# A change to a kernel

A Trainium2 kernel in raw Bass. Each change is traced through the code before it is run; then its result is given, and at the end why.

## The inputs

From the reference program:

~~~python
D_MODEL = 1024
BATCH = 1
SEQ = 256
DEPTH = 1
ATT_Q_HEADS = 8
ATT_KV_HEADS = 2
ATT_HEAD_DIM = 64
WINDOW = 128
ATT_BLOCK = 128
GLA_HEADS = 4
GLA_DK = 64
GLA_DV = 128
GLA_GATE_RANK = 16
GLA_GATE_NORMALIZER = 16.0
GLA_CHUNK = 64
N_EXPERTS = 32
TOP_K = 4
D_EXPERT = 1024
SWIGLU_LIMIT = 7.0
SWIGLU_ALPHA = 1.702
MOE_BLOCK = 128
NORM_EPS = 1e-6
ATT_WIDTH = ATT_Q_HEADS * ATT_HEAD_DIM
ATT_KV_WIDTH = ATT_KV_HEADS * ATT_HEAD_DIM
GLA_K_WIDTH = GLA_HEADS * GLA_DK
GLA_V_WIDTH = GLA_HEADS * GLA_DV
MIX_WIDTH = ATT_WIDTH + GLA_V_WIDTH
IN_SPLITS = (ATT_WIDTH, ATT_KV_WIDTH, ATT_KV_WIDTH, GLA_K_WIDTH, GLA_K_WIDTH, GLA_V_WIDTH, GLA_V_WIDTH, GLA_GATE_RANK)
IN_WIDTH = 2 * ATT_WIDTH + 2 * ATT_KV_WIDTH + 2 * GLA_K_WIDTH + 2 * GLA_V_WIDTH + GLA_GATE_RANK - ATT_WIDTH
HEAD_DIM = 64
NSA_HEADS = 4
NSA_W = NSA_HEADS * HEAD_DIM
NSA_CMP_LEN = 32
NSA_CMP_STRIDE = 16
NSA_CMP_HIDDEN = 256
NSA_SEL_BLOCK = 64
NSA_TOPN = 16
NSA_WINDOW = 512
MOBA_HEADS = 4
BIG = 1e9
def setup_inputs(seed=0):
    out = dict(first_inputs(seed))
    for name, value in second_inputs(seed + 1).items():
        if name != "x":
            out[name + "_2"] = value
    for name, value in third_inputs(seed + 2).items():
        if name != "x":
            out[name + "_3"] = value
    return out
def setup_inputs(seed=0):
    import zlib
    import numpy as np
    out = dict(_drawn_inputs(seed))
    spreads = {}
    factors = {'g_post_mix': 2.821,
     'g_post_ffn': 5.619,
     'sinks': 3.042,
     'b_mlp1': 4.62,
     'b_mlp2': 5.574,
     'c_3': 8.0,
     'w_ada_3': 8.0,
     'b_ada_3': 8.0,
     'norm1_3': 8.0,
     'norm2_3': 8.0,
     'w_in_3': 8.0,
     'w_ret_o_3': 8.0,
     'q_norm_3': 8.0,
     'kv_norm_3': 8.0,
     'w_uq_3': 8.0,
     'w_ukv_3': 8.0,
     'w_mla_o_3': 8.0,
     'w_out_3': 8.0,
     'w_grp_3': 8.0,
     'b_grp_3': 64.0,
     'w_exp_3': 8.0,
     'b_exp_3': 64.0,
     'w1_3': 8.0,
     'w3_3': 8.0,
     'w2_3': 8.0,
     'final_norm_3': 7.933}
    for name, (base, spread) in spreads.items():
        noise = np.random.default_rng([zlib.crc32(name.encode()), seed]).standard_normal(out[name].shape)
        drawn = base * np.exp(spread * noise) if base else spread * noise
        out[name] = __import__('jax').numpy.asarray(drawn.astype(out[name].dtype))
    for name, factor in factors.items():
        out[name] = (out[name] * factor).astype(out[name].dtype)
    return out
~~~

## The kernel

This version passes the check below. Parts that the changes do not touch are left out, as marked.

~~~python
from contextlib import ExitStack
import numpy as np
import concourse.bass as bass
from concourse import mybir
F32 = mybir.dt.float32
ALU = mybir.AluOpType
ACT = mybir.ActivationFunctionType
AX = mybir.AxisListType
P = 128
S = 256
NT = S // P
D = 1024
KT = D // P
E1, F1 = 32, 1024
# ... lines 15 to 17 left out
NCMP = 15
# ... lines 19 to 23 left out
BANK = 512
# ... lines 25 to 29 left out
PASSES = E1 + TOP1 * S // C1
C3 = 32
JOBS = 4
QUADS = E3 // JOBS
# ... lines 34 to 37 left out
THROUGH, ORDER, OF_PASS = 1, 1 + E1, 1 + 2 * E1
END1 = OF_PASS + PASSES + 2
OF_CHOICE = END1
COUNT3 = OF_CHOICE + PASSES + 2
THROUGH3 = COUNT3 + 1
QUAD_OF = THROUGH3 + QUADS
WORK_COLUMNS = QUAD_OF + PASSES3 + 2
NIOTA = 96
PART = 4
# ... lines 47 to 55 stand in the diff
    ("retT", [], 4), ("reto", [2, 2], 0), ("cqT", [], 3), ("uq", [4, 4], 0), ("ukv", [8], 0),
    ("mlaT", [], 4), ("mlao", [3, 1], 0), ("mergeT", [], 4), ("out3", [3, 1], 0),
# ... lines 58 to 60 left out
    first, end, first_slab, release, product, slab = {}, {}, {}, [], 0, 0
# ... lines 62 to 68 left out
        end[name] = product
    return first, end, first_slab, release
def constants():
    p, j = np.arange(P)[:, None], np.arange(2 * P)[None, :]
    rel = p + P - j
    window = np.where((rel >= 0) & (rel < P), 0.0, NEG)
    causal = np.where(rel >= 0, 0.0, NEG)
# ... lines 76 to 118 left out
def build(nc, I, out, rel_scratch):
    first, end, first_slab, release = product_plan()
    landed = landed_plan()
    with ExitStack() as ctx:
        def sb(name, shape):
            return ctx.enter_context(nc.sbuf_tensor(name, shape, F32))
        def sem(name):
            return ctx.enter_context(nc.semaphore(name))
        ring = sb("ring", [P, SLOTS, SLAB])
        X = sb("X", [P, NT, D])
# ... lines 129 to 131 left out
        Y = HTY[:, KT * S:].rearrange("p (a d) -> p a d", a=NT)
# ... lines 133 to 138 left out
        BIAS = sb("BIAS", [P, 8, S])
        BIASC = sb("BIASC", [P, NT, 4, NCMP])
# ... lines 141 to 149 left out
        work = ctx.enter_context(nc.sbuf_tensor("work", [P, WORK_COLUMNS], mybir.dt.int32))
# ... lines 151 to 187 left out
        att_stat = [{n: stat[:, 144 + 32 * b + 4 * i:148 + 32 * b + 4 * i]
                     for i, n in enumerate(("max", "shift", "sum", "inv", "sink"))} for b in range(2)]
        relv = Y[0:8, 1, 0:BANK]
        onehot = Y[0:33, 1, BANK:2 * BANK]
        slab_landed = [sem(f"slab_landed{i}") for i in range(SLOTS + EARLY)]
        product_ready, product_free = sem("product_ready"), sem("product_free")
        rel_consts_landed, consts_landed, first_landed = sem("rel_consts_landed"), sem("consts_landed"), sem("first_landed")
        vec_landed = [sem(f"vec_landed{i}") for i in range(GVSLOTS)]
        vec_used = sem("vec_used")
        zeros_ready, zeros_again = sem("zeros_ready"), sem("zeros_again")
        rel_stored, rel_landed = sem("rel_stored"), sem("rel_landed")
        moe1_params_landed = sem("moe1_params_landed")
        block2_params_landed, tables_landed = sem("block2_params"), sem("tables")
        x_landed, stored = sem("x_landed"), sem("stored")
        dve_step, act_step = sem("dve_step"), sem("act_step")
        var_ready, std_ready = sem("var_ready"), sem("std_ready")
        cond_ready, h1_ready, loglog_ready = (sem(n) for n in ("cond_ready", "h1_ready", "loglog_ready"))
        mix_ready, h2_ready, route_shift, route_exp, gates_ready = (sem(n) for n in (
            "mix_ready", "h2_ready", "route_shift", "route_exp", "gates_ready"))
        m1 = {n: sem("m1_" + n) for n in (
            "counted", "listed", "masked", "pick", "pick_back", "gather", "slots_read", "turn_tokens", "gather_read", "back", "back_read",
# ... lines 209 to 217 stand in the diff
            "turn_read", "down", "down_read", "back", "back_read", "sum", "step")}
        m3_landed = [sem(f"m3_landed{i}") for i in range(6)]
        m3_half_used = [sem(f"m3_half_used{h}") for h in range(2)]
        out_root = sem("out_root")
        x1_ready, blocks_ready, conv_gated, conv_ready, convln_ready, keep_ready, log_ready = (sem(n) for n in (
            "x1_ready", "blocks_ready", "conv_gated", "conv_ready", "convln_ready", "keep_ready", "log_ready"))
        y2_ready, relu_ready, x2_ready, u1_ready, cq_ready, rope_ready = (sem(n) for n in (
            "y2_ready", "relu_ready", "x2_ready", "u1_ready", "cq_ready", "rope_ready"))
        ret_scores, ret_decayed, ret_out, ret_copied, ret_ready, mlarope_ready = (sem(n) for n in (
            "ret_scores", "ret_decayed", "ret_out", "ret_copied", "ret_ready", "mlarope_ready"))
        ret_gated, merge_ready, u2_ready, final_ready, mla_ready, convsilu_ready = (sem(n) for n in (
            "ret_gated", "merge_ready", "u2_ready", "final_ready", "mla_ready", "convsilu_ready"))
        att = {n: sem("att_" + n) for n in (
            "scores", "scores_read", "shift", "probs", "turned", "turned_copied", "out", "out_read", "sink")}
        lin = {n: sem("lin_" + n) for n in ("spans", "span_exp", "spans_weighed", "parts", "part_exp", "parts_weighed", "merged")}
        sS, sP, sPT = carve(6400, 4, S), carve(7424, 4, S), carve(8448, 2, 4, P)
        BIASR, BIASCR, flip = carve(6400, 8, S), carve(8448, NT, 4, NCMP), carve(8704, P)
        ada_bias = [scr[0:6 * D // P, col:col + P] for col in (6144, 5120)]
# ... lines 236 to 240 left out
        GVV, GG = carve(2304, NT, BANK), carve(3328, NT, BANK)
        GA, GZ, GL, CUM = carve(4352, S), carve(4608, 2, S), carve(5120, 2, S), carve(5632, 2, S)
# ... lines 243 to 248 stand in the diff
        PICK, PICKG = borrow(3072, NT, C1), borrow(3136, NT, STRIPS1, C1)
        GT, EPLACE, MASK = borrow(3392, NT, E1), borrow(3456, NT, E1), borrow(3520, NT, E1)
# ... lines 251 to 254 left out
        OFFSET1, WORK = borrow(3980, PASSES + 2), borrow(5440, END1)
        KEY, LAST, KEPT, SWAP = borrow(4046, E1), borrow(4078, E1), borrow(4110, E1), borrow(5440 + END1, E1)
        CHOICE, MOVED = borrow(5440 + END1 + E1, PASSES + 2), borrow(5440 + END1 + E1 + PASSES + 2, PASSES + 2)
        least, star, gap = stat[:, 141:142], stat[:, 142:143], stat[:, 143:144]
        gatesT, b2row, GTWICE = borrow(4160, P), borrow(4416, BANK), borrow(4928, NT, 2, E1)
        m1_slabs = [shaped(ring[:, j, :], (2, 2 * F1)) for j in range(3)] + [
            MOD[:, 1:5, :].rearrange("p (k m) d -> p k (m d)", k=2), shaped(HTY[:, :], (4, D)), carve(9216, 4, D)]
        flat_h = H.rearrange("p a d -> p (a d)")
        KL, KN = shaped(flat_h[:, 0:D], (len(WIDE), 2, P)), shaped(flat_h[:, D:2 * D], (len(NARROW), 2, S))
        LD = shaped(HTY[:, 0:8 * S], (2, PART, S))
        AT = shaped(flat_h[:, D:2 * D], (4, S)), shaped(HTY[:, D:D + 4 * P], (4, P))
        NP = shaped(HTY[:, 0:D], (len(NARROW) * NT, 4, P // 2))
# ... lines 267 to 277 left out
        convw = carve(2944, 2, 32)
# ... lines 279 to 328 left out
        def bias_of(u, pair):
            kind, t, grp, nk, _ = units[u]
# ... lines 331 to 338 left out
        def values_of(u, kt, h):
            kind, _, grp, _, _ = units[u]
# ... lines 341 to 346 left out
            if kind == "win":
                return VW[:, kt, :]
            if kind == "moba":
# ... lines 350 to 363 left out
        block = ctx.enter_context(nc.Block())
        def kpn(ap):
# ... lines 366 to 372 stand in the diff
            at = [0]
            def slab():
                s = at[0]
                at[0] += 1
                if s >= SLOTS + EARLY:
                    sp.wait_ge(product_ready, release[s - SLOTS - (EARLY if s < 2 * SLOTS + EARLY else 0)])
                return s
            def load(s, dst, src):
                sp.dma_start(dst, src).then_inc(slab_landed[place(s)], 16)
# ... lines 382 to 385 left out
            with nc.allow_non_contiguous_dma("short vectors"):
                for dst, src in ((cvec[:, 0, :], I["c"][0].rearrange("(p k) -> p k", k=KT)),
                                 (cvec[:, 1, :], I["c_3"][0].rearrange("(p k) -> p k", k=KT)),
                                 (ada_bias[0], I["b_ada"][0].rearrange("(n c) -> n c", c=P)), (ident[:, :], I["c_ident"])):
                    sp.dma_start(dst, src).then_inc(first_landed, 16)
            sp.dma_start(X[:, :, :], I["x"][0].rearrange("(a p) n -> p a n", p=P)).then_inc(x_landed, 16)
            def ada_view(ap):
                return ap.rearrange("(p k) n -> p k n", k=KT)
            wide = list(range(0, 6 * D + 1, BANK))
# ... lines 395 to 399 left out
            def choice(position):
                return sp.value_load(work[0:1, bass.ds(position + ORDER, 1)], min_val=0, max_val=E1 - 1)
            def expert_slab(e, j, dst=None):
                if j < 4:
                    src = I["w_mlp1"][0][e][2 * P * j:2 * P * (j + 1), :].rearrange("(p k) n -> p k n", p=P)
                    sp.dma_start(m1_slabs[j] if dst is None else dst, src).then_inc(m1_landed[j], 16)
                else:
# ... lines 407 to 421 stand in the diff
                    sp.wait_ge(m1_slab_used[j], through)
                    expert_slab(own, j)
                if begin:
                    behind = choice(e + 1)
# ... lines 426 to 431 stand in the diff
                expert_slab(1, j, m1_arrivals[j])
# ... lines 433 to 448 stand in the diff
            for kv in range(2):
                s = slab()
# ... lines 451 to 466 left out
            for grp in range(2):
# ... lines 468 to 470 left out
                for half in range(2):
                    dst = shaped(places[place(s)][:, 2304:3072], (3, 4, 64))[:, :, :, 32 * half:32 * half + 32]
# ... lines 473 to 482 left out
            def expert_slab(q, j, dst=None, landed=None):
                dst = m3_slabs[j] if dst is None else dst
                landed = m3_landed[j] if landed is None else landed
                if j < 4:
                    k0, first_expert = 2 * BANK // 2 * (j // 2), JOBS * q + 2 * (j % 2)
                    for x, w in enumerate((w1, w3e)):
                        sp.dma_start(dst[:, :, x], w[bass.ds(first_expert, 2)][:, k0:k0 + BANK, :].rearrange("e (p k) n -> p e k n", p=P))\
                            .then_inc(landed, 16)
                else:
                    sp.dma_start(dst, w2.rearrange("(q e) (p c) n -> c q p e n", e=JOBS, c=2)[j - 4][bass.ds(q, 1)].rearrange("q p e n -> (q p) e n"))                        .then_inc(landed, 16)
            def arrivals(q):
                for j in range(2):
                    sp.wait_ge(moved[j], q + E1)
                    expert_slab(q, j, m3_arrivals[j])
            def next_quad(q, begin, arrivals_first=False):
                through = sp.value_load(work[0:1, bass.ds(q + (THROUGH3 - 1), 1)], min_val=1, max_val=PASSES3)
                sp.wait_ge(m3_half_used[1], through)
# ... lines 500 to 503 left out
                sp.wait_ge(m3["down"], through)
# ... lines 505 to 508 left out
            sp.wait_ge(merge_ready, NT)
# ... lines 510 to 512 left out
            sp.wait_ge(product_ready, end["out3"])
            for j in (3, 4, 5):
                expert_slab(0, j)
            sp.wait_ge(u2_ready, NT)
            expert_slab(1, 0, m3_arrivals[0])
            sp.wait_ge(product_ready, end["route3"])
            expert_slab(1, 1, m3_arrivals[1])
            sp.wait_ge(m3["counted"], 1)
            next_quad(1, True, arrivals_first=True)
            with sp.Fori(2, QUADS - 1) as q:
                next_quad(q, True)
            next_quad(QUADS - 1, False)
            for a in range(NT):
                sp.wait_ge(final_ready, a + 1)
                sp.dma_start(out[0][P * a:P * (a + 1), :], H[:, a, :]).then_inc(stored, 16)
            sp.wait_ge(stored, 16 * NT)
        @block.gpsimd
        def _(pool):
            n = [0]
            def const(dst, src, landed=consts_landed):
                n[0] += 1
                pool.dma_start(dst, src).then_inc(landed, 16)
            def row(ap):
                return ap.partition_broadcast(P)
            def vector(v):
                if v >= GVSLOTS:
                    pool.wait_ge(vec_used, v - GVSLOTS + 1)
                name = VECTORS[v]
                src = I[name] if name == "final_norm_3" else I[name][0]
# ... lines 542 to 548 stand in the diff
                                                   (KC[:, :, :], 0.0))):
                    pool.memset(area, value).then_inc(zeros_ready, 1)
                    pool.wait_ge(zeros_ready, i + 1)
                pool.wait_ge(slab_landed[place(first_slab["in1"])], landed[first_slab["in1"]])
                vector(1)
                vector(2)
                const(window[:, :], I["c_window"])
                const(causal[:, :], I["c_causal"])
                const(diag[:, :], I["c_diag"])
                const(same[:, :], I["c_same"])
                const(heads2[:, :], I["c_heads2"])
                const(tri[:, :], I["c_tri"])
                const(iota, I["c_iota"])
                const(wr1[:, :, :], kpn(I["w_router"][0]))
                const(wr3[:, :, 0:G3], kpn(I["w_grp_3"][0]))
                const(wr3[:, :, G3:], kpn(I["w_exp_3"][0]))
                const(wgu[:, :], I["w_gla_gate_up"][0])
                const(b_gate, I["b_gla_gate"][0].rearrange("(c p) -> p c", p=P))
                const(conv_bias, I["conv_dw_b_2"][0].rearrange("(c p) -> p c", p=P))
                const(cmp_pe, I["nsa_cmp_pe_2"][0].rearrange("a (j r) d -> (r d) a j", r=2))
                const(b_router, row(I["b_router"][0]))
                const(b_route3[:, 0:G3], row(I["b_grp_3"][0]))
                const(b_route3[:, G3:], row(I["b_exp_3"][0]))
                const(qn_row, row(I["q_norm_3"][0]))
                const(kvn_row, row(I["kv_norm_3"][0]))
                const(gla_norm, row(I["g_gla_norm"][0]))
                const(sinks, row(I["sinks"][0]))
                const(conv_g, row(I["conv_ln_g_2"][0]))
                const(conv_b, row(I["conv_ln_b_2"][0]))
                const(hgrn_g, row(I["hgrn_norm_g_2"][0]))
# ... lines 579 to 584 stand in the diff
            with nc.allow_non_contiguous_dma("every sixteenth distance"):
                for t in range(NT):
# ... lines 587 to 610 stand in the diff
            for kv in range(2):
                pool.dma_start(cmp_b1[kv], I["nsa_cmp_b1_2"][0][kv:kv + 1, :]).then_inc(block2_params_landed, 16)
# ... lines 613 to 618 left out
            pool.dma_start(decay, I["c_decay"].rearrange("p (h s) -> p h s", h=4)).then_inc(tables_landed, 16)
            pool.dma_start(ropes, I["c_ropes"].rearrange("p (h s) -> p h s", h=4)).then_inc(tables_landed, 16)
# ... lines 621 to 627 stand in the diff
                through = pool.value_load(work[0:1, bass.ds(q + (THROUGH3 - 1), 1)], min_val=1, max_val=PASSES3)
                for j in range(2):
                    pool.wait_ge(m3_landed[j], 32 * q)
                    pool.wait_ge(m3_half_used[0], through)
                    pool.sem_inc(moving, 1)
                    pool.tensor_copy(m3_slabs[j], m3_arrivals[j]).then_inc(moved[j], 1)
        @block.tensor
        def _(pe):
            done = [0]
            def bank():
                if done[0] >= PBANKS:
                    pe.wait_ge(product_free, done[0] - PBANKS + 1)
                return ps[:, done[0] % PBANKS, :]
            def close(mm):
                mm.then_inc(product_ready, 1)
                done[0] += 1
            def weights(s):
                pe.wait_ge(slab_landed[place(s)], landed[s])
# ... lines 646 to 722 left out
            def queries_of(u, pair):
                kind, t, grp, _, _ = units[u]
# ... lines 725 to 728 left out
            def keys_of(u, pair):
                kind, t, grp, nk, _ = units[u]
# ... lines 731 to 733 left out
            def scores(u):
                kind, t, grp, nk, _ = units[u]
# ... lines 736 to 747 left out
            def attend(u):
                kind, t, grp, nk, width = units[u]
# ... lines 750 to 822 left out
            pe.wait_ge(first_landed, 16 * n_first)
# ... lines 824 to 831 left out
            pe.wait_ge(rel_consts_landed, 16 * n_rel)
# ... lines 833 to 836 left out
            pe.wait_ge(product_free, end["h1T"])
# ... lines 838 to 859 left out
            b = bank()
            pe.wait_ge(product_free, end["in1"])
            pe.wait_ge(consts_landed, 16 * n_consts)
# ... lines 863 to 874 stand in the diff
                if i == 2:
                    linear_products(0)
# ... lines 877 to 882 left out
            turn(H, h2_ready)
# ... lines 884 to 886 left out
            b = bank()
# ... lines 888 to 893 left out
            close(mm)
# ... lines 895 to 900 left out
            def start_sums():
                pe.wait_ge(m1["gates_read"], 1)
                pe.wait_ge(moe1_params_landed, 64)
# ... lines 904 to 927 left out
                mm.then_inc(m1["back"], 1)
            def up(n, e):
# ... lines 930 to 942 stand in the diff
                    mm.then_inc(m1_slab_used[j], 1)
                for c in range(STRIPS1):
# ... lines 945 to 953 left out
            def down(n, e, j):
                if j == 4:
                    pe.wait_ge(m1["turn_read"], n + 1)
                pe.wait_ge(m1_landed[j], 16 * e + 16)
# ... lines 958 to 965 left out
                mm.then_inc(m1_slab_used[j], 1)
            def scatter(n, last=False):
# ... lines 968 to 973 left out
                mm.then_inc(m1["sum" if last else "scatter"], 1)
# ... lines 975 to 989 left out
            pe.sem_inc(m1["scatter"], 1)
# ... lines 991 to 1007 left out
            pe.wait_ge(product_free, end["x1T"])
# ... lines 1009 to 1020 left out
            for i in range(4):
# ... lines 1022 to 1025 left out
                if i in (1, 2):
                    features([col(wi, S), col(wi, S + P)])
                if i == 3:
# ... lines 1029 to 1034 stand in the diff
                weights(s)
                w = slot(s, 16, S)
                b = bank()
                for k in range(16):
                    for c in range(2):
                        pe.matmul(b[64 * c:64 * c + NCMP, 0:P], BLOCKS[:, kv, k, :], w[:, k, P * c:P * (c + 1)], start=k == 0, stop=False)
                r = 32 * (kv + 1)
                for c in range(2):
                    mm = pe.matmul(b[64 * c:64 * c + NCMP, 0:P], ones[r:r + 1, 0:NCMP], cmp_b1[kv][:, P * c:P * (c + 1)],
                                   start=False, stop=True)
                close(mm)
            pe.wait_ge(product_free, end["cmp2"] - 3)
            b = bank()
            for kv in range(2):
                mm = pe.transpose(b[:, P * kv:P * (kv + 1)], CMID[:, kv, :], ident[:, :])
            close(mm)
            pe.wait_ge(product_free, end["cmp2"] - 2)
            b = bank()
            for half in range(2):
                mm = mm_k(b[64 * half:64 * half + 64, 0:NCMP], lambda k: cw2[:, 0, k, :], lambda k: CHID[:, 0, k, :], 2)
# ... lines 1055 to 1057 left out
            pe.wait_ge(product_free, end["cmp2"])
# ... lines 1059 to 1207 left out
            def up(n, q, h):
                if h == 0:
                    pe.wait_ge(m3["gather_read"], 2 * n + 2)
                for j in (2 * h, 2 * h + 1):
                    if j < 2:
                        pe.wait_ge(moved[j], q + (1 + E1))
# ... lines 1214 to 1221 left out
            def scatter(n, last=False):
                pe.wait_ge(m3["back_read"], n + 1)
                pe.wait_ge(m3["down_read"], n + 1)
                for a in range(NT):
# ... lines 1226 to 1228 left out
                    if last:
                        mm.then_inc(m3["sum"], 1)
# ... lines 1231 to 1270 left out
        def _(act):
# ... lines 1272 to 1278 left out
            def product():
                g = done[0]
                act.wait_ge(product_ready, g + 1)
                done[0] += 1
                return ps[:, g % PBANKS, :]
            def read(dst, src, func=ACT.Copy, **kw):
                act.activation(dst, src, func, **kw).then_inc(product_free, 1)
            def two(b, n=S):
                return b[:, 0:2 * n].rearrange("p (c n) -> p c n", c=2)
# ... lines 1288 to 1315 left out
            def attention(u0, u1, between=lambda i: None):
                for u in range(u0, u1):
                    kind, t, grp, nk, _ = units[u]
# ... lines 1319 to 1358 left out
            def log_sigmoid_part(dst, src):
                step(act.activation(dst, src, ACT.Abs))
                step(act.activation(dst, dst, ACT.Exp, scale=-1.0))
                act.activation(dst, dst, ACT.Ln, bias=1.0).then_inc(loglog_ready, 1)
            act.wait_ge(first_landed, 16 * n_first)
# ... lines 1364 to 1371 left out
            act.wait_ge(rel_consts_landed, 16 * n_rel)
            b = product()
            read(relv, b[0:8, :])
            act.wait_ge(product_free, end["rel"])
            act.dma_start(rel_scratch, relv).then_inc(rel_stored, 16)
# ... lines 1377 to 1389 left out
            act.wait_ge(consts_landed, 16 * n_consts)
            b = product()
            act.activation(GZ[:, 0, :], b[:, 0:S], ACT.Identity, bias=b_gate[:, 0:1])
# ... lines 1393 to 1401 stand in the diff
                if i == 1:
                    decays(0)
# ... lines 1404 to 1433 left out
            def outputs(n):
                act.wait_ge(m1["scatter"], n + 1)
                act.wait_ge(m1_slab_used[5], n + 1)
# ... lines 1437 to 1455 left out
            act.wait_ge(m1["sum"], 1)
# ... lines 1457 to 1461 left out
            read(convw[:, :, 0:CONVW], two(product(), 32)[:, :, 0:CONVW])
# ... lines 1463 to 1475 left out
            read(CG[:, :, :], two(product()), ACT.Sigmoid)
            read(QH[:, :, :], two(product()))
# ... lines 1478 to 1483 stand in the diff
            act.wait_ge(log_ready, 1)
            act.activation(FH[:, :, :], FH[:, :, :], ACT.Sigmoid, scale=-1.0).then_inc(keep_ready, 1)
            for kv in range(2):
                b = product()
                act.activation(CMID[0:NCMP, kv, :], b[0:NCMP, 0:P], ACT.Gelu_apprx_tanh)
                read(CMID[64:64 + NCMP, kv, :], b[64:64 + NCMP, 0:P], ACT.Gelu_apprx_tanh)
            read(CHID[:, :, :, :], product()[:, 0:2 * P].rearrange("p (a c n) -> p a c n", a=2, c=2)[:, :, :, 0:NCMP])
            b = product()
            act.activation(KC[0:64, 0, :], b[0:64, 0:NCMP], ACT.Copy)
            read(KC[64:P, 1, :], b[64:P, 0:NCMP])
            read(VC[0:NCMP, :], product()[0:NCMP, 0:64])
# ... lines 1495 to 1593 left out
            for a in range(NT):
                act.wait_ge(m3["sum"], a + 1)
# ... lines 1596 to 1599 left out
        def _(dve):
# ... lines 1601 to 1610 left out
            def vector(ahead=0):
                v = vectors[0] + ahead
                dve.wait_ge(vec_landed[v % GVSLOTS], 16 * (v // GVSLOTS + 1))
                return GV[:, v % GVSLOTS, :]
# ... lines 1615 to 1653 left out
            def add_gated_norm(src, gate, semaphore, value):
# ... lines 1655 to 1676 left out
            def shift(u):
                kind, t, grp, nk, _ = units[u]
# ... lines 1679 to 1695 left out
            def finish(u):
                kind, t, grp, nk, width = units[u]
# ... lines 1698 to 1700 left out
                    step(dve.tensor_tensor(st["sum"], st["sum"], st["sink"], ALU.add))
                else:
                    step(dve.tensor_scalar(st["sum"], st["sum"], 1e-30, None, ALU.max))
# ... lines 1704 to 1710 left out
                dst = Y[:, t, at:at + 4 * width].rearrange("p (h d) -> p h d", h=4)
# ... lines 1712 to 1797 left out
            dve.wait_ge(x_landed, 16)
# ... lines 1799 to 1801 left out
            dve.wait_ge(product_free, first["ada1a"] + 5)
            gain_scale(1)
            for a in range(NT):
                step(dve.scalar_tensor_tensor(H[:, a, :], X[:, a, :], rstd[:, a:a + 1], MOD[:, 1, :], ALU.mult, ALU.mult))
            dve.wait_ge(product_free, end["ada1a"])
            for a in range(NT):
                tell(dve.tensor_tensor(H[:, a, :], H[:, a, :], MOD[:, 0, :], ALU.add), h1_ready, a + 1)
            dve.wait_ge(consts_landed, 16 * n_consts)
            dve.wait_ge(zeros_ready, 5)
            log_sigmoid_sums(1, GZ, GL[:, :, :], CUM, 1.0 / 16.0)
            def between_windows(i):
# ... lines 1813 to 1818 left out
                if i == 2:
                    weigh_parts(0, GQ, GK)
# ... lines 1821 to 1826 stand in the diff
            gain_gate(2)
            gain_scale(4)
            for a in range(NT):
                dve.wait_ge(product_free, end["out1"] - 2 * (NT - 1 - a))
                add_gated_norm_tile(H, 2, a)
                rms_modulate_tile(X, 3, 4, h2_ready, a)
# ... lines 1833 to 1844 left out
            def pick(e, offset, n, astep):
                astep(dve.tensor_copy(gcur.unsqueeze(2), GT[:, :, bass.ds(e, 1)]))
# ... lines 1847 to 1868 left out
            through = WORK[:, THROUGH:THROUGH + E1]
# ... lines 1870 to 1892 left out
            tell(dve.tensor_copy(work[:, 0:OF_PASS], WORK[:, 0:OF_PASS]), m1["counted"], 1)
# ... lines 1894 to 1919 left out
            step(dve.tensor_scalar(OFFSET1, iota[:, 0:PASSES + 2], float(C1), None, ALU.mult))
            def expert_of(n):
                return dve.value_load(work[0:1, n + OF_CHOICE:n + OF_CHOICE + 1] if isinstance(n, int) else work[0:1, bass.ds(n + OF_CHOICE, 1)],
                                      min_val=0, max_val=E1 - 1)
            def expert_pass(n):
                own = [0]
                def astep(ins):
                    own[0] += 1
                    ins.then_inc(m1["step"], 1)
                    dve.wait_ge(m1["step"], EXPERT_STEPS * n + own[0])
# ... lines 1930 to 1933 left out
                pick(expert_of(n + 1), OFFSET1[:, n + 1:n + 2] if isinstance(n, int) else OFFSET1[:, bass.ds(n + 1, 1)], n + 1, astep)
                activation(n, astep)
                assert own[0] == EXPERT_STEPS, own[0]
            expert_pass(0)
            n_passes = dve.value_load(work[0:1, 0:1], min_val=E1, max_val=PASSES)
# ... lines 1939 to 1944 stand in the diff
            step(dve.memset(CMID, 0.0))
            kct = KCT.rearrange("p a (m q r) -> p a q m r", q=8, r=2)
            for kv in range(2):
                for r in range(2):
                    for jh in range(2):
                        hs = slice(64 * r, 64 * r + 64)
                        ins = dve.tensor_tensor(
                            BLOCKS[hs, kv, 8 * jh:8 * jh + 8, :], kct[hs, kv, :, jh:jh + NCMP, r],
                            cmp_pe[hs, kv, 8 * jh:8 * jh + 8].unsqueeze(2).to_broadcast([64, 8, NCMP]), ALU.add)
# ... lines 1954 to 1958 left out
            for c in range(2):
                step(dve.tensor_scalar(CACC[:, c, :], CA[:, c, 0:S], convw[:, c, 0:1], conv_bias[:, c:c + 1], ALU.mult, ALU.add))
            dve.wait_ge(zeros_again, 2)
            log_sigmoid_sums(2, FH, HLOG[:, :, :], HCUM, 1.0)
            def taps(i):
                each = -(-(CONVW - 1) // n_nsa)
                for k in range(1 + each * i, min(CONVW, 1 + each * (i + 1))):
                    for c in range(2):
                        ins = dve.scalar_tensor_tensor(CACC[:, c, :], CA[:, c, k:k + S], convw[:, c, k:k + 1], CACC[:, c, :],
# ... lines 1968 to 1972 left out
            def between_units(i):
# ... lines 1974 to 1982 left out
                    weigh_parts(1, QH, FH)
                if i == 4:
# ... lines 1985 to 1990 stand in the diff
            dve.wait_ge(product_free, end["ada3b"])
            for a in range(NT):
# ... lines 1993 to 1998 left out
            add_layer_norm(H, (end["out2"] - 2, end["out2"]), lambda a: dve.sem_inc(y2_ready, 1))
# ... lines 2000 to 2005 left out
            add_layer_norm(H, (end["ff2"], end["ff2"]), lambda a: rms_modulate_tile(X, 0, 1, u1_ready, a))
            dve.wait_ge(tables_landed, 32)
            for i, r in enumerate((RQ, RK)):
# ... lines 2009 to 2057 left out
            dve.sem_inc(mla_ready, 1)
# ... lines 2059 to 2077 left out
            for a in range(NT):
                own = INGROUP[:, a, 0:E3].rearrange("p (g e) -> p g e", g=G3)
# ... lines 2080 to 2121 left out
            tell(dve.tensor_copy(work[:, COUNT3:QUAD_OF], WORK3[:, 0:1 + QUADS]), m3["counted"], 1)
# ... lines 2123 to 2143 left out
            def quad_of(n):
                return dve.value_load(work[0:1, n + QUAD_OF:n + QUAD_OF + 1] if isinstance(n, int) else work[0:1, bass.ds(n + QUAD_OF, 1)],
                                      min_val=0, max_val=QUADS - 1)
            dve.wait_ge(m3["gather"], 2)
            pick(JOBS * quad_of(1), OFFSET3[:, 1:2], 1, step)
            def quad_pass(n):
                own = [0]
                def astep(ins):
                    own[0] += 1
                    ins.then_inc(m3["step"], 1)
                    dve.wait_ge(m3["step"], QUAD_STEPS * n + own[0])
# ... lines 2155 to 2188 left out
~~~

## The check

Each version is built for the chip and then run in the instruction-level simulator with its race detector on. The run must end, and the outputs must be finite and agree with the reference within bounds. A version can fail by a data race, a semaphore race, a deadlock, NaN or inf, wrong values, a read of memory that it has not written, or a refusal by the build. The simulator fills memory that was never written with NaN and refuses most reads of bytes that still belong to an earlier tile. The race detector takes semaphore waits and drains, with what follows from them, as order. Queue order serves between TensorE's matmuls and transposes, except in the row-tile case below; on another engine it does not order a compute instruction's write after an earlier compute instruction's read, whatever the distance. It also counts as data races, when nothing orders them, two engines on one PSUM bank and 32-partition quadrant, reads included; two matmuls from different row tiles of one tiling mode into one bank and quadrant; and two Pool instructions in which different Q7 cores both read or both write the same 16 partitions, the cores being counted from each operand's start partition. A wait on an engine's compute instruction covers its earlier compute instructions. Most reads of SBUF or PSUM bytes last written under another tensor's name are refused, padding included.

## Change 1, to the kernel above

~~~diff
--- before.py
+++ after.py
@@ -47,9 +47,9 @@
 WIDE, NARROW = (128, 64, 32, 16), (8, 4)
 LEVELS = WIDE + NARROW
 STAGES = [
-    ("ada1a", [2] * 4, 0), ("rel", [], 1), ("h1T", [], 4), ("in1", [2, 3, 2, 2, 2], 0), ("gate1", [], 1), ("flip", [], 5),
+    ("ada1a", [2] * 4, 0), ("rel", [], 1), ("h1T", [], 4), ("in1", [2, 3, 2, 2, 2], 0), ("gate1", [], 1),
     ("ada1b", [2] * 6, 7), ("ada1c", [2] * 2, 2), ("mix1T", [], 4), ("out1", [3, 1], 0), ("h2T", [], 4), ("route1", [], 1), ("rank1", [], 1),
-    ("x1T", [], 4), ("convw", [], 1), ("in2", [4, 3, 2, 2, 2, 2], 0), ("cmp2", [1, 1], 3), ("ada3", [2] * 6, 7), ("ada3b", [2] * 2, 3),
+    ("x1T", [], 4), ("convw", [], 1), ("in2", [4, 3, 2, 2, 2, 2], 0), ("flip", [], 5), ("cmp2", [1, 1], 3), ("ada3", [2] * 6, 7), ("ada3b", [2] * 2, 3),
     ("ada3c", [2] * 3, 1), ("ada3d", [2], 0), ("pw2", [], 1), ("mix2T", [], 4), ("out2", [3, 1], 0), ("y2T", [], 4), ("ff1", [2] * 8, 0),
     ("ff2", [1] * 8, 0),
     ("u1T", [], 4), ("in3", [2] * 10, 0), ("gates3", [2] * 4, 0),
@@ -209,9 +209,10 @@
             "up", "up_read", "glu", "sig", "hidden", "turn", "turn_read", "gates_turned", "gates_read", "down_read",
             "scatter", "sum", "sum_read", "step")}
         m1_slab_used = [sem(f"m1_slab_used{j}") for j in range(6)]
-        moved, moving = [sem(f"moved{j}") for j in range(2)], sem("moving")
+        moved, moving = [sem(f"moved{j}") for j in range(4)], sem("moving")
         early_landed = slab_landed[SLOTS:]
         m1_landed = [sem(f"m1_landed{i}") for i in range(6)]
+        m1_half_landed, x_stored = sem("m1_half_landed"), sem("x_stored")
         m1_row_landed = sem("m1_row_landed")
         m3 = {n: sem("m3_" + n) for n in (
             "counted", "listed", "masked", "pick", "pick_back", "gather", "gather_read", "sil", "hidden", "turn",
@@ -243,6 +244,8 @@
         XG, XS, GPT = carve(0, KT, C1), carve(256, S), carve(512, S)
         aT = carve(768, 2, P)
         m1_arrivals = [carve(1024 + SLAB * j, 2, 2 * F1) for j in range(2)]
+        m1_half_arrivals = [X.rearrange("p a d -> p (a d)"), BIAS.rearrange("p h s -> p (h s)")]
+        x_scratch = nc.dram_tensor("x_scratch", (S, D), F32, kind="Internal").ap().rearrange("(a p) n -> p a n", p=P)
         b1row, YS = borrow(1024, BANK), borrow(1536, BANK)
         glu, lin1, sig, aS = borrow(2048, S), borrow(2304, S), borrow(2560, S), borrow(2816, S)
         PASSED1, EMORE = borrow(1536, PASSES // 2 + 1, E1), borrow(1536, E1, S // C1)
@@ -366,7 +369,7 @@
             return ap.rearrange("(k p) n -> p k n", p=P)
         def slot(s, k, n, off=0):
             return shaped(places[place(s)][:, off:off + k * n], (k, n))
-        n_first, n_rel, n_consts = 4, 3, 24
+        n_first, n_rel, n_consts = 4, 2, 24
         first_gains = (2, 3, 0, 1)
         @block.sync
         def _(sp):
@@ -407,15 +410,18 @@
                     sp.dma_start(m1_slabs[j].rearrange("p (t k) n -> p t k n", t=2),
                                  I["w_mlp2"][0][e][BANK * (j - 4):BANK * (j - 3), :].rearrange("(t p k) n -> p t k n", t=2, p=P))\
                         .then_inc(m1_landed[j], 16)
+            def expert_half(e, k, dst, landed=None):
+                src = I["w_mlp1"][0][e][4 * P:6 * P, :].rearrange("(p k) n -> p k n", p=P)
+                landed = (m1_landed[2], m1_half_landed)[k] if landed is None else landed
+                sp.dma_start(dst, src[:, k, :]).then_inc(landed, 16)
             def expert_row(e):
                 sp.dma_start(b1row[0:P:32, :], I["b_mlp1"][0][bass.ds(e, 1), :].rearrange("e (c n) -> (e c) n", c=4))\
                     .then_inc(m1_row_landed, 16)
             def next_expert(e, begin):
                 through = sp.value_load(work[0:1, bass.ds(e + (THROUGH - 1), 1)], min_val=1, max_val=PASSES)
                 own = choice(e)
-                for j in (2, 3):
-                    sp.wait_ge(m1_slab_used[j], through)
-                    expert_slab(own, j)
+                sp.wait_ge(m1_slab_used[3], through)
+                expert_slab(own, 3)
                 sp.wait_ge(m1["up"], through)
                 expert_row(own)
                 for j in (4, 5):
@@ -426,6 +432,9 @@
                     for j in range(2):
                         sp.wait_ge(moved[j], e + 1)
                         expert_slab(behind, j, m1_arrivals[j])
+                    for k in range(2):
+                        sp.wait_ge(moved[2 + k], e + 1)
+                        expert_half(behind, k, m1_half_arrivals[k])
             sp.wait_ge(mix_ready, 1)
             expert_slab(0, 5)
             for j in range(2):
@@ -433,16 +442,23 @@
             sp.wait_ge(product_ready, end["out1"])
             for j in range(2):
                 sp.dma_start(m1_slabs[j], I["w_mlp1"][0][0][2 * P * j:2 * P * (j + 1), :].rearrange("(p k) n -> p k n", p=P)).then_inc(early_landed[j], 16)
-            expert_slab(0, 2)
+            for k in range(2):
+                expert_half(0, k, m1_slabs[2][:, k, :], early_landed[k])
             sp.wait_ge(h2_ready, NT)
             expert_slab(0, 3)
             expert_row(0)
+            sp.dma_start(x_scratch, X[:, :, :]).then_inc(x_stored, 16)
+            expert_half(1, 1, m1_half_arrivals[1])
             sp.wait_ge(product_ready, end["route1"])
             expert_slab(0, 4)
+            sp.wait_ge(x_stored, 16)
+            expert_half(1, 0, m1_half_arrivals[0])
             sp.wait_ge(m1["counted"], 1)
             with sp.Fori(1, E1 - 1) as e:
                 next_expert(e, True)
             next_expert(E1 - 1, False)
+            sp.wait_ge(moved[2], E1)
+            sp.dma_start(X[:, :, :], x_scratch).then_inc(x_landed, 16)
             n_passes = sp.value_load(work[0:1, 0:1], min_val=E1, max_val=PASSES)
             sp.wait_ge(m1["up"], n_passes)
             column_slabs(I["w_in_2"][0], [0, 512, 908, 1420, 1932, 2444, 2956])
@@ -542,7 +558,6 @@
                 pool.dma_start(GV[:, v % GVSLOTS, :], row(src)).then_inc(vec_landed[v % GVSLOTS], 16)
             with nc.allow_non_contiguous_dma("short vectors"):
                 vector(0)
-                const(flip, I["c_flip"], rel_consts_landed)
                 const(onehot, I["c_onehot"], rel_consts_landed)
                 const(tab[0:32, :], I["rel_bias_2"].rearrange("h b -> b h"), rel_consts_landed)
                 for i, (area, value) in enumerate(((tab[32:33, :], 1.0), (ones[:, :], 1.0), (BD[:, :, :, :], 0.0),
@@ -579,6 +594,31 @@
             assert n[0] == n_rel + n_consts
             pool.wait_ge(product_free, end["h1T"])
             pool.memset(KN, 0.0).then_inc(zeros_ready, 1)
+            vector(3)
+            pool.wait_ge(h2_ready, NT)
+            for a in range(NT):
+                for half in range(2):
+                    r = E1 * (2 * a + half)
+                    pool.dma_start(b2row[r:r + E1, :], I["b_mlp2"][0][:, BANK * half:BANK * (half + 1)]).then_inc(moe1_params_landed, 16)
+            for j in range(2):
+                pool.wait_ge(early_landed[j], 16 + 32)
+                pool.sem_inc(moved[j], 1)
+                pool.sem_inc(moved[2 + j], 1)
+            pool.wait_ge(m1["counted"], 1)
+            with pool.Fori(1, E1) as e:
+                through = pool.value_load(work[0:1, bass.ds(e + (THROUGH - 1), 1)], min_val=1, max_val=PASSES)
+                for j in range(2):
+                    pool.wait_ge(m1_landed[j], 16 * e)
+                    pool.wait_ge(m1_slab_used[j], through)
+                    pool.sem_inc(moving, 1)
+                    pool.tensor_copy(m1_slabs[j], m1_arrivals[j]).then_inc(moved[j], 1)
+                for k, landed_half in enumerate((m1_landed[2], m1_half_landed)):
+                    pool.wait_ge(landed_half, 16 * e)
+                    pool.wait_ge(m1_slab_used[2], through)
+                    pool.sem_inc(moving, 1)
+                    pool.tensor_copy(m1_slabs[2][:, k, :], m1_half_arrivals[k]).then_inc(moved[2 + k], 1)
+            pool.wait_ge(m1["sum"], 1)
+            pool.dma_start(flip, I["c_flip"]).then_inc(rel_landed, 16)
             pool.wait_ge(rel_stored, 16)
             rs = rel_scratch
             pool.dma_start(BIASR, bass.AP(rs.tensor, 0, [[1, P], [BANK, 8], [1, S]])).then_inc(rel_landed, 16)
@@ -587,24 +627,6 @@
                     for h in range(4):
                         pool.dma_start(BIASCR[:, t, h, :], bass.AP(rs.tensor, 159 - P * t + BANK * h, [[1, P], [16, NCMP]]))\
                             .then_inc(rel_landed, 16)
-            vector(3)
-            pool.wait_ge(h2_ready, NT)
-            for a in range(NT):
-                for half in range(2):
-                    r = E1 * (2 * a + half)
-                    pool.dma_start(b2row[r:r + E1, :], I["b_mlp2"][0][:, BANK * half:BANK * (half + 1)]).then_inc(moe1_params_landed, 16)
-            for j in range(2):
-                pool.wait_ge(early_landed[j], 16 + 16)
-                pool.sem_inc(moved[j], 1)
-            pool.wait_ge(m1["counted"], 1)
-            with pool.Fori(1, E1) as e:
-                through = pool.value_load(work[0:1, bass.ds(e + (THROUGH - 1), 1)], min_val=1, max_val=PASSES)
-                for j in range(2):
-                    pool.wait_ge(m1_landed[j], 16 * e)
-                    pool.wait_ge(m1_slab_used[j], through)
-                    pool.sem_inc(moving, 1)
-                    pool.tensor_copy(m1_slabs[j], m1_arrivals[j]).then_inc(moved[j], 1)
-            pool.wait_ge(m1["sum"], 1)
             pool.dma_start(cw2, I["nsa_cmp_w2_2"][0].rearrange("a (c p) n -> p a c n", p=P)).then_inc(block2_params_landed, 16)
             pool.dma_start(pww, kpn(I["conv_pw_w_2"][0])).then_inc(block2_params_landed, 16)
             pool.dma_start(convrow, I["conv_dw_w_2"][0]).then_inc(block2_params_landed, 16)
@@ -621,7 +643,7 @@
             for v in range(8, 11):
                 vector(v)
             for j in range(2):
-                pool.wait_ge(early_landed[j], 32 + 32)
+                pool.wait_ge(early_landed[j], 48 + 32)
                 pool.sem_inc(moved[j], 1)
             pool.wait_ge(m3["counted"], 1)
             with pool.Fori(1, QUADS) as q:
@@ -863,12 +885,6 @@
             for c in range(2):
                 mm = pe.matmul(b[:, S * c:S * (c + 1)], wgu[:, P * c:P * (c + 1)], GA[0:16, :], start=True, stop=True)
             close(mm)
-            pe.wait_ge(rel_landed, 16 * (1 + 4 * NT))
-            for i in range(4):
-                b = bank()
-                close(pe.matmul(b, flip, BIASR[:, 2 * i:2 * i + 2, :], start=True, stop=True))
-            b = bank()
-            close(pe.matmul(b[:, 0:NT * 4 * NCMP], flip, BIASCR, start=True, stop=True))
             def rest_of_modulation(i):
                 for x in range(2):
                     modulation("ada1b", 0, 4 + 2 * i + x)
@@ -930,13 +946,15 @@
                 if not (isinstance(n, int) and n == 0):
                     pe.wait_ge(m1["up_read"], n)
                 for j in range(4):
-                    if j < 2:
+                    if j < 3:
                         pe.wait_ge(moved[j], e + 1)
                     else:
                         if j == 3:
                             pe.wait_ge(m1_row_landed, 16 * e + 16)
                         pe.wait_ge(m1_landed[j], 16 * e + 16)
                     for i in range(2):
+                        if 2 * j + i == 5:
+                            pe.wait_ge(moved[3], e + 1)
                         for c in range(STRIPS1):
                             mm = pe.matmul(ps[C1 * c:C1 * (c + 1), 0, :], XG[:, 2 * j + i, :],
                                            m1_slabs[j][:, i, BANK * c:BANK * (c + 1)], start=j + i == 0, stop=False)
@@ -1029,6 +1047,12 @@
                     tokens(lambda k: wi[:, k, 0:S], S)
                 if i in (0, 3):
                     tokens(lambda k: wi[:, k, S:2 * S], S)
+            pe.wait_ge(rel_landed, 16 * (2 + 4 * NT))
+            for i in range(4):
+                b = bank()
+                close(pe.matmul(b, flip, BIASR[:, 2 * i:2 * i + 2, :], start=True, stop=True))
+            b = bank()
+            close(pe.matmul(b[:, 0:NT * 4 * NCMP], flip, BIASCR, start=True, stop=True))
             pe.wait_ge(blocks_ready, 1)
             for kv in range(2):
                 s = first_slab["cmp2"] + kv
@@ -1393,9 +1417,6 @@
             read(GZ[:, 1, :], b[:, S:2 * S], ACT.Identity, bias=b_gate[:, 1:2])
             act.wait_ge(product_free, end["gate1"])
             log_sigmoid_part(GL[:, :, :], GZ[:, :, :])
-            for i in range(4):
-                read(BIAS[:, 2 * i:2 * i + 2, :], two(product()))
-            read(BIASC[:, :, :, :].rearrange("p t h n -> p (t h n)"), product()[:, 0:NT * 4 * NCMP])
             def rest_of_modulation(i):
                 modulation(0, 4 + 2 * i)
                 modulation(0, 5 + 2 * i)
@@ -1478,6 +1499,9 @@
             read(FH[:, :, :], two(product()))
             read(IH[:, :, :], two(product()))
             read(GH[:, :, :], two(product()), ACT.Sigmoid)
+            for i in range(4):
+                read(BIAS[:, 2 * i:2 * i + 2, :], two(product()))
+            read(BIASC[:, :, :, :].rearrange("p t h n -> p (t h n)"), product()[:, 0:NT * 4 * NCMP])
             act.wait_ge(conv_gated, 1)
             act.wait_ge(product_free, end["in2"])
             log_sigmoid_part(HLOG[:, :, :], FH[:, :, :])
@@ -1821,6 +1845,7 @@
                     weigh_spans(0, GQ, GK)
                 if i == 3:
                     merge(0, end["ada1b"])
+            dve.wait_ge(rel_stored, 16)
             attention(0, n_window, between_windows)
             dve.wait_ge(product_free, end["ada1c"])
             head_norm(0, Y[:, :, BANK:], GG[:, :, :], P, 1)
@@ -1939,6 +1964,7 @@
             with dve.Fori(1, n_passes) as n:
                 expert_pass(n)
             gain_gate(5)
+            dve.wait_ge(x_landed, 32)
             add_gated_norm(Y, 5, m1["sum_read"], NT)
             dve.sem_inc(x1_ready, 1)
             dve.wait_ge(product_free, end["in2"])
@@ -1985,6 +2011,7 @@
                     weigh_spans(1, QH, FH)
                 if i == 6:
                     merge(1, end["ada3"])
+            dve.wait_ge(product_free, end["flip"])
             attention(n_window, n_window + n_nsa, between_units)
             dve.wait_ge(product_free, end["ada3b"] - 1)
             head_norm(1, Y[:, :, 768:], GH[:, :, :], 64, 2)
~~~

### Trace

1. The hunks in order.
- `STAGES`: "flip" (5 products) moves from after "gate1" to after "in2".
- Semaphores: `moved` grows from 2 to 4; `m1_half_landed` and `x_stored` are new.
- New views `m1_half_arrivals` over X and BIAS; new DRAM tensor `x_scratch`.
- `n_rel` 3 to 2.
- SP: `expert_half` is added; `next_expert` drops slab 2 and loads two halves ahead; X is saved to DRAM and restored after the experts.
- Pool: the `c_flip` const goes; rel loads and flip move behind `m1["sum"]`; slab 2 is copied in halves; `early_landed` waits become 48 and 80.
- PE: the flip products move behind in2; `up` waits on `moved[2]` and `moved[3]`.
- ACT: the five flip reads move.
- DVE: new waits on `rel_stored`, `x_landed` 32 and `end["flip"]`.

2. Product numbering. The plan comes from `STAGES`, so all names shift together. PE closes 4 + 1 flip banks after the last in2 tokens and before `blocks_ready`. ACT takes 4 + 1 products after `GH` and before the two `CMID` products. Both match "in2", "flip", "cmp2". The offsets `end["cmp2"] - 3` and `- 2` count backwards inside cmp2 and keep their meaning. Closed.

3. Could the new flip position deadlock? PE waits `rel_landed`; Pool issues those DMAs after `m1["sum"]`, which PE signalled before in2, and after `rel_stored`, from an early ACT DMA. ACT keeps draining banks and reaches the flip reads before its wait on `conv_gated`. DVE builds BLOCKS from `end["in2"]` and needs no flip product. No cycle.

4. Counts. `rel_landed` receives flip 1, BIASR 1 and 4·NT = 8 loads, so 160; PE waits `16 * (2 + 4 * NT)` = 160. `rel_consts_landed` receives onehot and tab, 32, equal to `16 * n_rel`; the assert on `n[0]` loses one on both sides. The Trainium skill's page "DMA: Bandwidth & Descriptors" says only the full 16 per DMA means landed; these waits ask for the full sums.

5. `early_landed[j]`. Before: 16 for the early slab and 16 for the w_mlp1 slab. Now `expert_half(0, k, ..., early_landed[k])` adds 16: total 48, and Pool waits `16 + 32`. `moved[j]` and `moved[2 + j]` are then raised by one. Half 0 is covered by `early_landed[0]`, half 1 by `early_landed[1]`. The third-block wait `48 + 32` adds the two m3 loads. Intermediate values cannot meet either wait.

6. Expert loop by hand. At e=1, `m1_landed[2]` holds 16 from `expert_half(1, 0)` and `m1_half_landed` 16 from `expert_half(1, 1)`; expert 0 no longer raises `m1_landed[2]`, so Pool's `16 * e` = 16 fits. The copies lift `moved[2]` and `moved[3]` to 2. SP waits for `moved[2 + k]` >= 2 before loading position 2 over the arrivals, giving 32. At e=15, the landed wait is 240, the copy gives `moved` = 16, and SP waits 16. At e=30 SP loads position 31, landed = 496. At e=31 Pool waits 496 and `moved` becomes 32; `next_expert(E1 - 1, False)` loads no more. Pool's writes to `m1_slabs[2]` wait `m1_slab_used[2] >= through`.

7. PE's `up`: j=2 now waits `moved[2] >= e + 1`, and `2 * j + i == 5` occurs only for j=2, i=1, where `moved[3]` is awaited. j=3 still reaches the else branch with the row wait. Does anything still need SP's own slab-2 load? Only j >= 3 waits on `m1_landed[j]` in `up`, with `down` for 4 and 5. In block 3, `moved[0]` and `moved[1]` still stand at 32 before their next increment, agreeing with `q + E1`.

8. Shapes and rows. Source rows 4P:6P as `(p k) n`, half k, are [128, 2048]. X flattened is 2·1024 = 2048, BIAS is 8·256 = 2048, and `m1_slabs[2][:, k, :]` is 2·F1 = 2048. Row 4P + 2p + k is the placement the old slab 2 had. Pool copies are SBUF to SBUF with start partition 0 on both sides, so each core stays on its own 16 partitions.

9. Is X overwritten while live? SP waits `h2_ready >= NT`, behind DVE's writes and norm reads of X. It stores X, waits `x_stored` 16, then writes the X arrival. Restoration waits `moved[2] >= E1` = 32, after the last copy has read X, and raises `x_landed` to 32. DVE waits 32 before `add_gated_norm(Y, 5, ...)`. The DRAM read follows the `x_stored` wait on the same sequencer. No printed line touches X between h2 and that add. Closed by `dve.wait_ge(x_landed, 32)`.

10. BIAS as arrival. It holds rel_bias_2 values for block 2, so moving its fill past the experts fits. Its last arrival read is Pool's copy that makes `moved[3]` 32; PE waits that in `up` for the last expert, and ACT's BIAS write follows a later PE product. DVE's read waits `product_free >= end["flip"]`. BIASC is not an arrival buffer.

11. BIASR, BIASCR and flip occupy scr 6400 to 8832, inside `m1_arrivals[1]` and under sS, sP, sPT. With SLAB 4096 that arrival spans 5120 to 9216. Pool's last read there raises `moved[1]`, which PE awaits before `m1["sum"]`, and Pool waits for that sum before issuing the DMAs. Later DVE writes to sS wait `end["flip"]`; those products' ACT reads follow PE's reads of BIASR. Does an in2 or compression operand sit in 6400 to 8832? Those carves (CMID, BLOCKS, cw2, convrow) are left out, so this cannot be settled; buffers alive through attention cannot lie under sS.

12. `relv` is in Y and is read by ACT's DMA to `rel_scratch`. The removed PE wait on `rel_landed` formerly put block 1's attention behind that read. Attention's `finish` writes Y[:, :, 0:512]-range columns; `dve.wait_ge(rel_stored, 16)` now stands before `attention(0, ...)`. The linear part writes Y from column 512, over `onehot`, whose only reader is the rel product, finished before `end["rel"]`. Restored.

13. The rest. `vector(3)` only moves earlier, and its vec_used guard stays. `moving` gains increments but has no printed wait. The change adds four semaphores. `x_scratch` is DRAM and costs no SBUF. SP's column_slabs into ring slot 2 stay behind `m1["up"] >= n_passes`, and `up` followed both half copies.

14. Weighing. Every printed count closes, and the borrowed X and BIAS have ordered hand-overs in both directions. The riskiest new access is the expert half over X, closed by `x_stored` before, `moved[2] >= E1` and `x_landed` 32 after. What remains is a possible data race from an unseen carve under BIASR after the first MoE. No printed line shows one, so the forecast is a pass.

Verdict before the run: it passes the check (chance of passing: 77 in 100).

### Result

The version passed the check. It also gave the right result on a Trainium2 chip.

## Why change 1 passed

A near version failed with a semaphore race:

~~~text
SemaphoreRace: Pool (I-599) waits for semaphore $177 m1_half_landed >= 16, which can be met by SP (I-98) (incremented it to 16) and also by SP (I-103) (incremented it to 32): on hardware the wait may pass after either.
~~~

From that version to this one:

~~~diff
--- before.py
+++ after.py
@@ -411,7 +411,8 @@
                                  I["w_mlp2"][0][e][BANK * (j - 4):BANK * (j - 3), :].rearrange("(t p k) n -> p t k n", t=2, p=P))\
                         .then_inc(m1_landed[j], 16)
-            def expert_half(e, k, dst):
+            def expert_half(e, k, dst, landed=None):
                 src = I["w_mlp1"][0][e][4 * P:6 * P, :].rearrange("(p k) n -> p k n", p=P)
-                sp.dma_start(dst, src[:, k, :]).then_inc((m1_landed[2], m1_half_landed)[k], 16)
+                landed = (m1_landed[2], m1_half_landed)[k] if landed is None else landed
+                sp.dma_start(dst, src[:, k, :]).then_inc(landed, 16)
             def expert_row(e):
                 sp.dma_start(b1row[0:P:32, :], I["b_mlp1"][0][bass.ds(e, 1), :].rearrange("e (c n) -> (e c) n", c=4))\
@@ -443,5 +444,5 @@
                 sp.dma_start(m1_slabs[j], I["w_mlp1"][0][0][2 * P * j:2 * P * (j + 1), :].rearrange("(p k) n -> p k n", p=P)).then_inc(early_landed[j], 16)
             for k in range(2):
-                expert_half(0, k, m1_slabs[2][:, k, :])
+                expert_half(0, k, m1_slabs[2][:, k, :], early_landed[k])
             sp.wait_ge(h2_ready, NT)
             expert_slab(0, 3)
@@ -601,9 +602,7 @@
                     pool.dma_start(b2row[r:r + E1, :], I["b_mlp2"][0][:, BANK * half:BANK * (half + 1)]).then_inc(moe1_params_landed, 16)
             for j in range(2):
-                pool.wait_ge(early_landed[j], 16 + 16)
+                pool.wait_ge(early_landed[j], 16 + 32)
                 pool.sem_inc(moved[j], 1)
-            for k, landed_half in enumerate((m1_landed[2], m1_half_landed)):
-                pool.wait_ge(landed_half, 16)
-                pool.sem_inc(moved[2 + k], 1)
+                pool.sem_inc(moved[2 + j], 1)
             pool.wait_ge(m1["counted"], 1)
             with pool.Fori(1, E1) as e:
@@ -615,5 +614,5 @@
                     pool.tensor_copy(m1_slabs[j], m1_arrivals[j]).then_inc(moved[j], 1)
                 for k, landed_half in enumerate((m1_landed[2], m1_half_landed)):
-                    pool.wait_ge(landed_half, 16 * e + 16)
+                    pool.wait_ge(landed_half, 16 * e)
                     pool.wait_ge(m1_slab_used[2], through)
                     pool.sem_inc(moving, 1)
@@ -645,5 +644,5 @@
                 vector(v)
             for j in range(2):
-                pool.wait_ge(early_landed[j], 32 + 32)
+                pool.wait_ge(early_landed[j], 48 + 32)
                 pool.sem_inc(moved[j], 1)
             pool.wait_ge(m3["counted"], 1)
~~~

The delicate place is the counting of slab 2's half loads. SP issues expert 0's halves, then, waiting for neither to land, expert 1's half 1 into BIAS. In the near version both half-1 loads raised `m1_half_landed`, to 16 and 32, while Pool waited for 16 before raising `moved[3]`. The message names exactly that wait and the two SP increments. On the chip the Trainium skill (DMA page) says two DMAs in flight sharing a semaphore can fill a count before the first has landed; likely, PE could then read an unfinished half (not run). The message does not name half 0, on `m1_landed[2]`.

Now expert 0 uses `early_landed[k]`, and Pool waits `16 + 32` = 48, the sum of three loads: early slab, w_mlp1 slab, half. Nothing further raises it until the third block's loads, which lie behind work that needed `moved`. `m1_half_landed` starts with expert 1, Pool waits `16 * e`, and SP issues the next load only after `sp.wait_ge(moved[2 + k], e + 1)`, which that wait and copy precede. The deciding rule is the message's: a wait must not be reachable by different increments.

The trace in hindsight. The forecast was right. Steps 5 and 6 decided it: 48 is the full sum on `early_landed[j]`, and each `16 * e` wait meets one load, since SP waits `moved[2 + k]` >= e + 1 first (496 at e = 31 recounts as 31 loads of 16). Step 14 ranked the loan of X as riskiest, while the near failure lay in the half-load count. Step 11 rested on left-out carves; the simulator pass settles its doubt of a race under BIASR for the simulator only. Step 9 rested on printed lines alone for X being untouched.

To carry over. When a prefetch is added to a DMA stream, check that the next load on a semaphore is issued only after a wait for the previous one, on the issuing engine or on one it has waited for, has passed, or that the wait asks for the sum of all loads in flight.
